# A change to a kernel

A Trainium2 kernel in raw Bass. Each change is traced through the code before it is run; then its result is given, and at the end why.

## The inputs

From the reference program:

~~~python
D_MODEL = 1024
BATCH = 1
SEQ = 256
DEPTH = 1
EPS = 1e-6
NEG_INF = -1e30
FORCE_BONUS = 1e4
NSA_HEADS = 8
NSA_KV_GROUPS = 2
NSA_HPG = NSA_HEADS // NSA_KV_GROUPS
NSA_HEAD_DIM = 64
CMP_BLOCK = 32
CMP_STRIDE = 16
CMP_HIDDEN = 128
SEL_BLOCK = 64
SEL_TOPK = 16
N_LOCAL_FORCED = 2
WINDOW = 512
SEL_Q_CHUNK = 64
Q_BLOCK = 128
MLA_HEADS = 8
MLA_Q_LORA = 256
MLA_KV_LORA = 128
MLA_NOPE_DIM = 64
MLA_ROPE_DIM = 32
MLA_V_DIM = 64
ROPE_THETA = 10000.0
PEER_HEADS = 8
PEER_N_KEYS = 128
PEER_N_EXPERTS = PEER_N_KEYS * PEER_N_KEYS
PEER_QUERY_DIM = 256
PEER_TOPK = 16
PEER_TOKEN_CHUNK = 256
NSA_Q_W = NSA_HEADS * NSA_HEAD_DIM
NSA_KV_W = NSA_KV_GROUPS * NSA_HEAD_DIM
NSA_GATE_W = 3 * NSA_HEADS
MLA_OUT_W = MLA_HEADS * MLA_V_DIM
IN_SPLITS = (NSA_Q_W, NSA_KV_W, NSA_KV_W, NSA_KV_W, NSA_KV_W, NSA_KV_W, NSA_KV_W, NSA_GATE_W,
             MLA_Q_LORA, MLA_KV_LORA, MLA_ROPE_DIM, D_MODEL, D_MODEL)
IN_WIDTH = sum(IN_SPLITS)
~~~

The reference program's inputs, by name, type and shape:

~~~text
x: float32 [1, 256, 1024]
positions: int32 [1, 256]
norm1_g: float32 [1, 1024]
w_in: float32 [1, 1024, 3768]
nsa_cmp_pos_k: float32 [1, 32, 64]
nsa_cmp_w1_k: float32 [1, 2048, 128]
nsa_cmp_w2_k: float32 [1, 128, 64]
nsa_cmp_pos_v: float32 [1, 32, 64]
nsa_cmp_w1_v: float32 [1, 2048, 128]
nsa_cmp_w2_v: float32 [1, 128, 64]
mla_q_norm_g: float32 [1, 256]
mla_kv_norm_g: float32 [1, 128]
mla_w_uq: float32 [1, 256, 768]
mla_w_ukv: float32 [1, 128, 1024]
w_branch_nsa: float32 [1, 512, 1024]
w_branch_mla: float32 [1, 512, 1024]
w_out: float32 [1, 1024, 1024]
norm2_g: float32 [1, 1024]
peer_w_query: float32 [1, 1024, 2048]
peer_sub_keys_1: float32 [1, 128, 128]
peer_sub_keys_2: float32 [1, 128, 128]
peer_expert_down: float32 [1, 16384, 1024]
peer_expert_up: float32 [1, 16384, 1024]
norm_f_g: float32 [1024]
~~~

## The kernel

This version passes the check below. Parts that the changes do not touch are left out, as marked.

~~~python
from contextlib import ExitStack
import numpy as np
import concourse.bass as bass
from concourse import mybir
F32 = mybir.dt.float32
U32 = mybir.dt.uint32
I32 = mybir.dt.int32
ALU = mybir.AluOpType
ACT = mybir.ActivationFunctionType
AXX = mybir.AxisListType.X
P = 128
DM = 1024
TOK = 256
NT = TOK // P
KC = DM // P
HD = 64
NH = 8
# ... lines 18 to 20 left out
NK = 128
TOP = 16
EPS = 1e-6
NEG = -1e30
LOWEST = -3e38
GELU_C = 0.044715
GELU_S = float(np.sqrt(2.0 / np.pi))
RING = 8
SLOTS = TOP
STEPS = 2 * NH
LAST = STEPS - 1
DIAGS = SLOTS
LAG = 5
PICKS = 4
# ... lines 35 to 37 left out
TAIL = STEPS * SLOTS - SLOTS - LAG
# ... lines 39 to 45 left out
        self.eng, self.sem, self.n, self.turn = eng, sem, 0, 0
    def link(self, ins):
        ins.then_inc(self.sem, 1)
        self.n += 1
        self.eng.wait_ge(self.sem, self.turn + self.n)
    def mark(self, ins):
        ins.then_inc(self.sem, 1)
        self.n += 1
    def wait(self):
        self.eng.wait_ge(self.sem, self.turn + self.n)
def bc(ap, dims):
    return bass.AP(ap.tensor, ap.offset, [list(ap.ap[0])] + [list(d) for d in dims])
# ... lines 58 to 64 left out
    slot = (TAIL + i // 2) % RING
    return False, slot, (TAIL + i // 2) // RING + 1 + turn
def block_program(nc, a, out):
    ctx = ExitStack()
    with ctx:
        def sb(name, words, dt=F32):
            return ctx.enter_context(nc.sbuf_tensor(name, [P, words], dt))
        def sem(name):
            return ctx.enter_context(nc.semaphore(name))
        region_q = sb("region_q", 16384)
        region_w = sb("region_w", 16384)
        x_sb = sb("x_sb", 2048)
# ... lines 77 to 87 stand in the diff
        o_mla1 = sb("o_mla1", 512)
        banks = [ctx.enter_context(nc.psum_tensor(f"bank{i}", [P, 512], F32)) for i in range(4)]
        xn_ps = ctx.enter_context(nc.psum_tensor("xn_ps", [P, DM], F32))
        banks += [xn_ps[:, 0:512], xn_ps[:, 512:DM]]
        banks += [ctx.enter_context(nc.psum_tensor(f"bank{i}", [P, 512], F32)) for i in (6, 7)]
        def view(t, at, *dims):
            n = int(np.prod(dims))
            v = t[:, at:at + n]
            if len(dims) == 2:
                return v.rearrange("p (a b) -> p a b", a=dims[0])
            if len(dims) == 3:
                return v.rearrange("p (a b c) -> p a b c", a=dims[0], b=dims[1])
            return v
        xs = view(x_sb, 0, 2, 1024)
        gt = view(gates, 0, 2, 2048)
        xTv = view(xT, 0, 8, 256)
        gfb = view(xT, 0, 1024)
        oTv = view(oT, 0, 8, 256)
# ... lines 106 to 108 left out
        at = [8192]
# ... lines 110 to 123 left out
        wq = view(region_q, 0, KC, 2048)
        wbn = view(region_w, 0, 4, 1024)
        wbm = view(region_w, 4096, 4, 1024)
        wo = view(region_w, 8192, KC, 1024)
        at[0] = 4096
# ... lines 129 to 144 left out
        pos_row = in_w(2, 16)
# ... lines 146 to 153 stand in the diff
            at[0] += int(np.prod(dims))
# ... lines 155 to 173 left out
        at[0] = 0
        q_tok = in_b(256)
        q_T = in_b(256)
        top_v = in_b(2, TOP)
        top_if = in_b(2, TOP)
        scrap = in_b(256)
        cand = in_b(256)
        scrap2 = in_b(256)
        hot = in_b(512)
        ts_v = in_b(TOP)
        ab_f = in_b(2, TOP)
        r12 = in_b(2, TOP)
        soft = [in_b(TOP) for _ in range(2)]
        hdn = in_b(TOP)
        gel = in_b(3, TOP)
# ... lines 189 to 195 stand in the diff
        chosen = [sb(f"chosen{b}", TOP, U32) for b in range(PICKS)]
        pos_i32 = sb("pos_i32", 2, I32)
# ... lines 198 to 200 left out
        g1_in = sem("g1_in")
# ... lines 202 to 207 stand in the diff
        rstd1, rstd_mla, rstd2, rstd3 = (sem(n) for n in ("rstd1", "rstd_mla", "rstd2", "rstd3"))
# ... lines 209 to 225 left out
        pt_mm, pt_cp, pv_mm, o_done = sem("pt_mm"), sem("pt_cp"), sem("pv_mm"), sem("o_done")
# ... lines 227 to 234 stand in the diff
        up_in = [sem(f"up_in{r}") for r in range(RING)]
        dn_used, up_used = sem("dn_used"), sem("up_used")
        poly_ready, tanh_ready, cof_ready, diag_ready = (sem(n) for n in ("poly_ready", "tanh_ready", "cof_ready", "diag_ready"))
        xn_in = sem("xn_in")
        hy_ready, ssq3, out_ready, out_sem = sem("hy_ready"), sem("ssq3"), sem("out_ready"), sem("out_sem")
        half_used, hg_ready, out_act = sem("half_used"), sem("hg_ready"), sem("out_act")
        own_pe = sem("own_pe")
        own_dve, own_act, own_pool = sem("own_dve"), sem("own_act"), sem("own_pool")
        UNITS = [(kind, t, j) for kind in ("sel", "win", "mla") for t in range(2) for j in range(4)]
# ... lines 244 to 257 left out
        def mg_bank(t, half):
            return ((4, 5), (0, 1))[t][half]
        def xt2_bank(t, half):
            return ((4, 5), (2, 3))[t][half]
        def wo_bank(t, half):
            return 2 + half
        def y_bank(t, n):
            return ((4, 6, 7, 5), (0, 1, 2, 3))[t][n]
        def tile_of(s):
            return s // NH
        def expert_bank(s, half):
# ... lines 269 to 280 stand in the diff
        block = ctx.enter_context(nc.Block())
        @block.sync
        def _(sp):
# ... lines 284 to 323 left out
            sp.wait_ge(pe_cp, 2)
            sp.wait_ge(vbd_ready, 1)
            sp.wait_ge(kc_cp, 1)
            sp.dma_start(wbm, a["wb_mla"].rearrange("(k p) n -> p k n", p=P)).then_inc(wbm_in, 16)
# ... lines 328 to 347 stand in the diff
            def rstd(dst, src, n):
                own.link(pool.tensor_scalar(out=dst, in0=src, scalar1=1.0 / n, scalar2=EPS, op0=ALU.mult, op1=ALU.add))
                return pool.tensor_tensor(out=dst, in0=dst, in1=stat[:, 63:64], op=ALU.pow)
# ... lines 351 to 397 left out
            def rstd_h(t):
# ... lines 399 to 405 stand in the diff
                    out=row, out_offset=None, in_=table,
# ... lines 407 to 417 stand in the diff
                if n >= TAIL + 2 * RING:
                    pool.wait_ge(up_used, n - 2 * RING + 1)
                elif low:
                    pool.wait_ge(dn_used, (STEPS - 1) * SLOTS + RING + slot + 1)
                elif n >= TAIL:
                    pool.wait_ge(up_used, TAIL - RING + (n - TAIL) // 2 + 1)
# ... lines 424 to 451 stand in the diff
            own.link(pool.tensor_scalar(out=stat[:, 27:28], in0=stat[:, 28:29], scalar1=stat[:, 25:26], scalar2=1.0 / DM,
                                        op0=ALU.add, op1=ALU.mult))
            pool.tensor_tensor(out=stat[:, 27:28], in0=stat[:, 27:28], in1=stat[:, 63:64], op=ALU.pow).then_inc(rstd3, 1)
        @block.scalar
        def _(act):
            own = Steps(act, own_act)
            def copy(out_, in_, scale=1.0):
                return act.activation(out_, in_, ACT.Copy, scale=scale)
# ... lines 460 to 519 left out
            for n, (kind, t, j) in enumerate(UNITS):
# ... lines 521 to 523 left out
                K = (t + 1) * P
# ... lines 525 to 535 left out
            for b in range(4):
                act.wait_ge(ot_mm, b + 1)
                t, part = b % 2, b // 2
                copy(oTv[:, 4 * part:4 * part + 4, tok_rows[t]], banks[b][:, :].rearrange("p (a b) -> p a b", a=4)).then_inc(ot_cp, 1)
            def mergedT_copy(t):
# ... lines 541 to 576 stand in the diff
                if s > 0:
                    act.wait_ge(up_used, (s - 1) * SLOTS + k + 1)
# ... lines 579 to 591 stand in the diff
            queryT_copy(2)
            gelu_tanh(0)
            for s in range(LAST):
                for k in range(SLOTS):
                    diagonal(k, s)
                if s == 0:
                    query_copy(3)
# ... lines 599 to 616 stand in the diff
                diagonal(k, LAST)
            for half in (1, 0):
                act.wait_ge(hy_ready, 3 - half)
                act.activation(gt[:, 1, cols[half]], xs[:, 1, cols[half]], ACT.Square,
# ... lines 621 to 627 stand in the diff
            link = own.link
            dve.wait_ge(x_in[0], 16)
            dve.tensor_tensor_reduce(out=gt[:, 0, DM:2 * DM], in0=xs[:, 0, :], in1=xs[:, 0, :], scale=1.0, scalar=0.0,
                                     op0=ALU.mult, op1=ALU.add, accum_out=stat[:, 0:1]).then_inc(ssq[0], 1)
# ... lines 632 to 766 left out
            for n in range(N + 3):
# ... lines 768 to 774 left out
                if n < N:
                    kind, t, j = UNITS[n]
                    K = (t + 1) * P
# ... lines 778 to 780 left out
                    for e, h in enumerate(heads(kind, j)):
                        bias = maskM[:, t * P:t * P + K] if kind == "mla" else biasN[:, h, t * P:t * P + K]
                        m = 4 * (n % 2) + e
                        dve.tensor_tensor_reduce(out=S_sb[n % 2][:, e, 0:K], in0=banks[e][:, 0:K], in1=bias,
                                                 scale=1.0, scalar=LOWEST, op0=ALU.add, op1=ALU.max, accum_out=mxs[:, m:m + 1]).then_inc(own_dve, 1)
# ... lines 786 to 788 left out
                    dve.tensor_scalar(out=mxs[:, m + 2:m + 4], in0=mxs[:, m:m + 2], scalar1=-1.0, scalar2=None, op0=ALU.mult).then_inc(s_max, 1)
# ... lines 790 to 824 stand in the diff
                yield
                own.wait()
# ... lines 827 to 835 left out
                own.wait()
# ... lines 837 to 842 stand in the diff
                                    banks[7][:, half * NK:(half + 1) * NK], scrap[:, half * NK:(half + 1) * NK])
                                   for half in range(2)])
                own.wait()
                dve.tensor_copy(top_if.rearrange("p a b -> p (a b)"), top_i[:, :]).then_inc(keys_read, 1)
# ... lines 847 to 849 left out
                own.wait()
                if p > 0:
# ... lines 852 to 858 stand in the diff
                own.wait()
                own.mark(dve.tensor_copy(ab_f.rearrange("p a b -> p (a b)"), ab_i[:, :]))
                yield
                own.wait()
                hot4 = hot.rearrange("p (h a b) -> p h a b", h=2, a=TOP)
# ... lines 864 to 876 left out
                dve.scalar_tensor_tensor(out=chosen[p % PICKS][:, :], in0=r12[:, 0, :], scalar=float(NK), in1=r12[:, 1, :],
                                         op0=ALU.mult, op1=ALU.add).then_inc(chosen_ready, 1)
                yield
            CHOOSE_TURNS = 15
            AHEAD = 7
# ... lines 882 to 898 stand in the diff
                    dve.wait_ge(diag_ready, (s - 1) * SLOTS)
                dve.tensor_tensor(out=cof[s % 2], in0=gel[:, 2, :], in1=soft[s % 2], op=ALU.mult).then_inc(cof_ready, 1)
            def add_y(t, half):
                part = xs[:, t, cols[half]]
                return dve.tensor_tensor(out=part, in0=part, in1=banks[2 * t + half][:, :], op=ALU.add)
            def add_row(k, at=slice(0, DM)):
                arrived, count = up_landed(LAST * SLOTS + k)
                dve.wait_ge(arrived, count)
                return dve.scalar_tensor_tensor(out=xs[:, 1, at], in0=up_row(LAST * SLOTS + k, at), scalar=cof[1][:, k:k + 1],
                                                in1=xs[:, 1, at], op0=ALU.mult, op1=ALU.add)
# ... lines 909 to 921 stand in the diff
                    dve.wait_ge(xn_in, 2 * tile_of(s) + 2)
                if s < 2:
                    picking = choose(s + 1)
                for k in range(SLOTS):
                    dot(k, s)
                    if s >= 2 and k == SLOTS - AHEAD:
# ... lines 928 to 939 stand in the diff
                        own.mark(add_y(0, 1))
                        own.wait()
# ... lines 942 to 946 left out
                coefficients(s)
# ... lines 948 to 954 stand in the diff
            dve.wait_ge(up_used, LAST * SLOTS + len(WEIGHED))
            link(add_y(1, 1))
            for k in HALVED[:-1]:
                link(add_row(k, cols[1]))
            add_row(HALVED[-1], cols[1]).then_inc(hy_ready, 1)
# ... lines 960 to 970 stand in the diff
            idn = ident[:, :]
            def mm(out_, lhsT, rhs, start=True, stop=True):
                return pe.matmul(out_, lhsT, rhs, start=start, stop=stop)
            own = Steps(pe, own_pe)
            def tr(out_, in_):
                return pe.transpose(out_, in_, idn)
# ... lines 977 to 1112 left out
            def scores(n):
                kind, t, j = UNITS[n]
                K = (t + 1) * P
# ... lines 1116 to 1171 left out
            for n in range(N + 3):
# ... lines 1173 to 1185 left out
                if n == N + 1:
# ... lines 1187 to 1229 stand in the diff
            def key_scores(p):
                pe.wait_ge(qt_cp, p + 1)
                if not isinstance(p, int) or p > 0:
                    pe.wait_ge(keys_read, p)
                for half in range(2):
                    last = mm(banks[7][:, half * P:(half + 1) * P], q_T[:, half * P:(half + 1) * P], skT[:, half * P:(half + 1) * P])
                last.then_inc(key_mm, 1)
# ... lines 1237 to 1252 left out
            pe.wait_ge(a_cp, 22)
# ... lines 1254 to 1280 stand in the diff
            pe.wait_ge(mg_cp, 4)
            def weigh_turn(t, k, s):
                pe.wait_ge(diag_ready, s * SLOTS + k + 1)
                pe.wait_ge(up_in[k % RING], (2 * s + k // RING + 1) * 16)
                for half in range(2):
                    last = mm(banks[2 * t + half][:, :], diag[:, k, :], ring_up[:, k % RING, cols[half]], False, False)
# ... lines 1287 to 1293 stand in the diff
            def step_turn(t, s, ask=None, ahead=0):
# ... lines 1295 to 1305 left out
            for k in range(SLOTS - 1):
# ... lines 1307 to 1317 left out
                if k == 12:
# ... lines 1319 to 1325 stand in the diff
            weigh(0, NH, start=True)
# ... lines 1327 to 1358 left out
~~~

## The check

Each version is built for the chip and then run in the instruction-level simulator with its race detector on. The run must end, and the outputs must be finite and agree with the reference within bounds. A version can fail by a data race, a semaphore race, a deadlock, NaN or inf, wrong values, a read of memory that it has not written, or a refusal by the build. The simulator fills memory that was never written with NaN and refuses most reads of bytes that still belong to an earlier tile.

## Change 1, to the kernel above

~~~diff
--- before.py
+++ after.py
@@ -77,11 +77,12 @@
         gates = sb("gates", 4096)
         xT = sb("xT", 2048)
         oT = sb("oT", 2048)
-        g2b = sb("g2b", 1024)
+        dn_spare = sb("dn_spare", 1024)
         pool_bd = sb("pool_bd", 6400)
         ident = sb("ident", 128)
         skT = sb("skT", 256)
         g1c = sb("g1c", 8)
+        g2c = sb("g2c", 8)
         gmc = sb("gmc", 3)
         stat = sb("stat", 64)
         io16 = sb("io16", 16)
@@ -146,8 +147,9 @@
         w2kd, w2v, hvrep = sb("w2kd", P)[:, :], sb("w2v", HD)[:, :], sb("hvrep", P)[:, :]
         cmpw = view(sb("cmpw", 320), 0, 5, 64)
         assert at[0] <= 16384
-        ring_dn = view(region_w, 0, RING, 1024)
-        ring_up = view(region_w, 8192, RING, 1024)
+        ring_dn = [gates[:, 0:1024], gates[:, 1024:2048], dn_spare[:, :], view(pool_bd, 5376, 1024)]
+        ring_dn += [view(region_w, 1024 * r, 1024) for r in range(4)]
+        ring_up = view(region_w, 4096, RING, 1024)
         at[0] = 0
         def in_b(*dims):
             v = view(pool_bd, at[0], *dims)
@@ -189,7 +191,7 @@
         cof = [in_b(TOP) for _ in range(2)]
         diag = in_b(DIAGS, P)
         d_stat = in_b(16)
-        assert at[0] <= 6400
+        assert at[0] <= 5376
         top_i = sb("top_i", 32, U32)
         pos_i = sb("pos_i", 16, U32)
         ab_i = sb("ab_i", 32, U32)
@@ -202,6 +204,7 @@
         vec_in, mla_w_in, cmp_w_in, g2_in, sk_sem, pos_in = (sem(n) for n in (
             "vec_in", "mla_w_in", "cmp_w_in", "g2_in", "sk_sem", "pos_in"))
         wbn_in, wbm_in, wo_in, wq_in, gf_in = (sem(n) for n in ("wbn_in", "wbm_in", "wo_in", "wq_in", "gf_in"))
+        wq01_in = sem("wq01_in")
         kk_in = sem("kk_in")
         id_ready, mask_ready, const_ready = sem("id_ready"), sem("mask_ready"), sem("const_ready")
         sk_mm, sk_cp = sem("sk_mm"), sem("sk_cp")
@@ -227,8 +230,9 @@
         ot_mm, ot_cp = sem("ot_mm"), sem("ot_cp")
         y_mm, y_used, merged = sem("y_mm"), sem("y_used"), sem("merged")
         mg_mm, mg_cp, wo_mm, h_ready = sem("mg_mm"), sem("mg_cp"), sem("wo_mm"), sem("h_ready")
-        ssq2, xt2_ready, xt2_mm, xt2_cp = sem("ssq2"), sem("xt2_ready"), sem("xt2_mm"), sem("xt2_cp")
+        ssq2, xt2_mm, xt2_cp, back_mm = sem("ssq2"), sem("xt2_mm"), sem("xt2_cp"), sem("back_mm")
         q_mm, q_cp, qt_mm, qt_cp, key_mm = (sem(n) for n in ("q_mm", "q_cp", "qt_mm", "qt_cp", "key_mm"))
+        qd_cp = sem("qd_cp")
         keys_read, top_ready, exp_ready, soft_ready = (sem(n) for n in ("keys_read", "top_ready", "exp_ready", "soft_ready"))
         chosen_ready = sem("chosen_ready")
         dn_in = [sem(f"dn_in{r}") for r in range(RING)]
@@ -269,12 +273,19 @@
             return 2 * tile_of(s) + half
         w_in = a["w_in"]
         tok_rows = [slice(t * P, (t + 1) * P) for t in range(2)]
-        def normed(t, half):
+        def mla_gate(t, half):
             return gt[:, t, DM + half * 512:DM + (half + 1) * 512]
+        xn1 = gt[:, 1, 0:DM]
+        def out1(half):
+            return gt[:, 1, DM + half * 512:DM + (half + 1) * 512]
+        first_qT = [banks[6][:, 0:P], banks[7][:, 256:256 + P]]
+        RSTD, GELU_C2, GELU_S1, HALF = 18, 36, 38, 40
+        def per_token(what, t):
+            return stat[:, what + t:what + t + 1]
         cols = [slice(half * 512, (half + 1) * 512) for half in range(2)]
         def up_row(n, at=slice(0, DM)):
             low, slot, _ = up_place(n)
-            return (ring_dn if low else ring_up)[:, slot, at]
+            return ring_dn[slot][:, at] if low else ring_up[:, slot, at]
         def up_landed(n):
             low, slot, count = up_place(n)
             return (dn_in if low else up_in)[slot], 16 * count
@@ -328,20 +339,22 @@
             sp.dma_start(wo, a["w_out"].rearrange("(k p) n -> p k n", p=P)).then_inc(wo_in, 16)
             sp.wait_ge(ot_cp, 4)
             sp.wait_ge(a_mm, CHUNK_UNITS[-1])
-            sp.dma_start(wq, a["w_query"].rearrange("(k p) n -> p k n", p=P)).then_inc(wq_in, 16)
+            query_columns = a["w_query"].rearrange("(k p) n -> p k n", p=P)
+            sp.dma_start(wq[:, :, 0:512], query_columns[:, :, 0:512]).then_inc(wq01_in, 16)
+            sp.dma_start(wq[:, :, 512:2048], query_columns[:, :, 512:2048]).then_inc(wq_in, 16)
             sp.wait_ge(wo_mm, 4)
             sp.dma_start(gfb, a["norm_f_g"].rearrange("(o n) -> o n", o=1).broadcast_to([P, DM])).then_inc(gf_in, 16)
             sp.wait_ge(out_ready, 1)
             sp.dma_start(out[tok_rows[0], :], xs[:, 0, :]).then_inc(out_sem, 16)
             for half in range(2):
                 sp.wait_ge((out_ready, out_act)[half], (2, 1)[half])
-                sp.dma_start(out[tok_rows[1], cols[half]], gt[:, 0, cols[half]]).then_inc(out_sem, 16)
+                sp.dma_start(out[tok_rows[1], cols[half]], out1(half)).then_inc(out_sem, 16)
             sp.wait_ge(out_sem, 48)
         @block.gpsimd
         def _(pool):
             own = Steps(pool, own_pool)
             pool.dma_start(g1c[:, :], a["norm1_g"].rearrange("o (k p) -> p (o k)", p=P), allow_slow_non_contiguous=True).then_inc(g1_in, 16)
-            pool.dma_start(g2b[:, :], a["norm2_g"].broadcast_to([P, DM])).then_inc(g2_in, 16)
+            pool.dma_start(g2c[:, :], a["norm2_g"].rearrange("o (k p) -> p (o k)", p=P), allow_slow_non_contiguous=True).then_inc(g2_in, 16)
             own.link(pool.memset(ident[:, :], 0.0))
             pool.affine_select(out=ident[:, :], in_=ident[:, :], compare_op=ALU.not_equal, fill=1.0, base=0,
                                pattern=[[-1, P]], channel_multiplier=1).then_inc(id_ready, 1)
@@ -399,7 +412,11 @@
                 pool.wait_ge(ssq2, 2 * t + 2)
                 own.link(pool.tensor_tensor(out=stat[:, 16 + t:17 + t], in0=stat[:, 32 + 2 * t:33 + 2 * t],
                                             in1=stat[:, 33 + 2 * t:34 + 2 * t], op=ALU.add))
-                rstd(stat[:, 18 + t:19 + t], stat[:, 16 + t:17 + t], DM).then_inc(rstd2, 1)
+                of_h = per_token(RSTD, t)
+                own.link(rstd(of_h, stat[:, 16 + t:17 + t], DM))
+                pool.tensor_scalar(out=per_token(GELU_C2, t), in0=of_h, scalar1=of_h, scalar2=GELU_C, op0=ALU.mult, op1=ALU.mult).then_inc(rstd2, 1)
+                pool.tensor_scalar(out=per_token(GELU_S1, t), in0=of_h, scalar1=GELU_S, scalar2=None, op0=ALU.mult).then_inc(rstd2, 1)
+                pool.tensor_scalar(out=per_token(HALF, t), in0=of_h, scalar1=0.5, scalar2=None, op0=ALU.mult).then_inc(rstd2, 1)
             rstd_h(0)
             def gather(row, arrived, table, k, s):
                 pool.indirect_dma_start(
@@ -407,11 +424,15 @@
                     in_offset=bass.IndirectOffsetOnAxis(ap=chosen[s % PICKS][:, k:k + 1], axis=0)).then_inc(arrived, 16)
             def down(n):
                 s, k = n // SLOTS, n % SLOTS
-                if k == 0:
-                    pool.wait_ge(chosen_ready, s + 1)
+                if n == 0:
+                    pool.wait_ge(chosen_ready, 1)
+                elif n == RING:
+                    pool.wait_ge(chosen_ready, 2)
+                elif k == 0:
+                    pool.wait_ge(chosen_ready, s + 2)
                 if n >= RING:
                     pool.wait_ge(dn_used, n - RING + 1)
-                gather(ring_dn[:, k % RING, :], dn_in[k % RING], a["expert_down"], k, s)
+                gather(ring_dn[k % RING], dn_in[k % RING], a["expert_down"], k, s)
             def up(n):
                 s, k = n // SLOTS, n % SLOTS
                 low, slot, turn = up_place(n)
@@ -424,28 +445,32 @@
                 elif n >= RING:
                     pool.wait_ge(up_used, n - RING + 1)
                 gather(up_row(n), up_landed(n)[0], a["expert_up"], k, s)
-            pool.wait_ge(y_mm, 6)
-            for n in range(SLOTS):
+            for n in range(14):
                 if n == RING // 2:
-                    pool.wait_ge(y_mm, 8)
+                    pool.wait_ge(y_mm, 6)
+                down(n)
+            pool.wait_ge(y_mm, 8)
+            for n in range(4):
+                up(n)
+                down(14 + n)
+            for n in range(18, 22):
                 down(n)
             pool.wait_ge(wo_mm, 4)
-            for n in range(LAG):
+            for n in range(4, RING):
                 up(n)
-                down(SLOTS + n)
-            for n in range(LAG, 2 * LAG):
-                up(n)
-                down(SLOTS + 2 * n - LAG)
-                down(SLOTS + 2 * n - LAG + 1)
-            for n in range(2 * LAG, STEPS * SLOTS):
+                down(18 + n)
+            done = 18 + RING
+            for n in range(RING, STEPS * SLOTS):
                 if n == SLOTS:
                     rstd_h(1)
                 if n == 10 * SLOTS:
                     pool.wait_ge(ssq3, 1)
                     rstd(stat[:, 26:27], stat[:, 24:25], DM).then_inc(rstd3, 1)
                 up(n)
-                if n + SLOTS + LAG < STEPS * SLOTS:
-                    down(n + SLOTS + LAG)
+                for _ in range(2):
+                    if done <= n + SLOTS + LAG and done < STEPS * SLOTS:
+                        down(done)
+                        done += 1
             pool.wait_ge(ssq3, 2)
             own.link(pool.tensor_scalar(out=stat[:, 25:26], in0=stat[:, 29:30], scalar1=DM * EPS, scalar2=None, op0=ALU.add))
             pool.wait_ge(ssq3, 3)
@@ -541,36 +566,45 @@
                 for half in range(2):
                     act.wait_ge(mg_mm, 2 * t + half + 1)
                     copy(xTv[:, 4 * half:4 * half + 4, tok_rows[t]],
-                         banks[mg_bank(t, half)][:, :].rearrange("p (a b) -> p a b", a=4)).then_inc(mg_cp, 1)
+                         banks[mg_bank(t, half)][:, :].rearrange("p (a b) -> p a b", a=4), 0.5).then_inc(mg_cp, 1)
             def square_h(t):
                 for half in range(2):
                     act.wait_ge(h_ready, 2 * t + half + 1)
                     at_sum = 32 + 2 * t + half
-                    act.activation(normed(t, half), xs[:, t, cols[half]], ACT.Square, accum_out=stat[:, at_sum:at_sum + 1]).then_inc(ssq2, 1)
-            def normedT_copy(t):
+                    act.activation(mla_gate(t, half), xs[:, t, cols[half]], ACT.Square, accum_out=stat[:, at_sum:at_sum + 1]).then_inc(ssq2, 1)
+            def scaledT_copy(t):
+                act.wait_ge(g2_in, 16)
                 for half in range(2):
                     act.wait_ge(xt2_mm, 2 * t + half + 1)
-                    copy(oTv[:, 4 * half:4 * half + 4, tok_rows[t]],
-                         banks[xt2_bank(t, half)][:, :].rearrange("p (a b) -> p a b", a=4)).then_inc(xt2_cp, 1)
-            def fill_xn(t):
-                for half in range(2):
-                    if t == 0:
-                        act.wait_ge(xt2_cp, 2)
-                    else:
-                        act.wait_ge(dn_used, NH * SLOTS)
-                    copy(xn_ps[:, cols[half]], normed(t, half)).then_inc(xn_in, 1)
+                    for k in range(4):
+                        last = copy(oTv[:, 4 * half + k, tok_rows[t]], banks[xt2_bank(t, half)][:, k * P:(k + 1) * P],
+                                    g2c[:, 4 * half + k:4 * half + k + 1])
+                    last.then_inc(xt2_cp, 1)
+            def back_copy():
+                for half in range(2):
+                    act.wait_ge(back_mm, half + 1)
+                    own.mark(copy(xn1[:, cols[half]], banks[xt2_bank(1, half)][:, :]))
+            def fill_xn1():
+                own.wait()
+                act.wait_ge(dn_used, NH * SLOTS)
+                for half in range(2):
+                    copy(xn_ps[:, cols[half]], xn1[:, cols[half]]).then_inc(xn_in, 1)
+            def first_query_copy():
+                act.wait_ge(q_mm, 1)
+                copy(q_T[:, 0:P], first_qT[0]).then_inc(qt_cp, 1)
             def query_copy(p):
-                act.wait_ge(q_mm, p + 1)
+                act.wait_ge(q_mm, p + 2)
                 copy(q_tok, banks[6][:, 0:256]).then_inc(q_cp, 1)
             def queryT_copy(p):
-                act.wait_ge(qt_mm, p + 1)
+                act.wait_ge(qt_mm, p)
                 copy(q_T, banks[6][:, 256:512]).then_inc(qt_cp, 1)
             def softmax_exp(p):
                 act.wait_ge(top_ready, p + 1)
-                act.activation(soft[p % 2], ts_v, ACT.Exp, bias=d_stat[:, 0:1], accum_out=d_stat[:, 1:2]).then_inc(exp_ready, 1)
+                act.activation(soft[p % 2], ts_v, ACT.Exp, bias=d_stat[:, 0:1], scale=per_token(RSTD, tile_of(p)),
+                               accum_out=d_stat[:, 1:2]).then_inc(exp_ready, 1)
             def gelu_tanh(s):
                 act.wait_ge(poly_ready, s + 1)
-                act.activation(gel[:, 1, :], gel[:, 0, :], ACT.Tanh, scale=GELU_S).then_inc(tanh_ready, 1)
+                act.activation(gel[:, 1, :], gel[:, 0, :], ACT.Tanh, scale=per_token(GELU_S1, tile_of(s))).then_inc(tanh_ready, 1)
             def diagonal(k, s):
                 if k == 0:
                     act.wait_ge(cof_ready, s + 1)
@@ -579,13 +613,10 @@
                 act.activation(diag[:, k, :], ident[:, :], ACT.Copy, scale=cof[s % 2][:, k:k + 1]).then_inc(diag_ready, 1)
             mergedT_copy(0)
             square_h(0)
-            normedT_copy(0)
-            query_copy(0)
-            queryT_copy(0)
-            fill_xn(0)
-            softmax_exp(0)
+            first_query_copy()
             query_copy(1)
             queryT_copy(1)
+            softmax_exp(0)
             mergedT_copy(1)
             softmax_exp(1)
             query_copy(2)
@@ -599,18 +630,20 @@
                     queryT_copy(3)
                     square_h(1)
                 if s == NH - 4:
-                    normedT_copy(1)
+                    scaledT_copy(1)
                 if s == NH + 1:
                     act.wait_ge(hy_ready, 1)
-                    act.activation(gt[:, 0, 0:DM], xs[:, 0, :], ACT.Square, accum_out=stat[:, 24:25]).then_inc(ssq3, 1)
+                    act.activation(gt[:, 1, 0:DM], xs[:, 0, :], ACT.Square, accum_out=stat[:, 24:25]).then_inc(ssq3, 1)
                 if s + 2 < STEPS:
                     softmax_exp(s + 2)
                 if s + 4 < STEPS:
                     query_copy(s + 4)
                     queryT_copy(s + 4)
+                if s == NH - 4:
+                    back_copy()
                 gelu_tanh(s + 1)
                 if s + 1 == NH - 1:
-                    fill_xn(1)
+                    fill_xn1()
             for k in WEIGHED:
                 diagonal(k, LAST)
             for nth, k in enumerate(HALVED):
@@ -621,7 +654,7 @@
                                accum_out=stat[:, 28 + half:29 + half]).then_inc(ssq3, 1)
             act.wait_ge(hg_ready, 1)
             act.wait_ge(rstd3, 2)
-            copy(gt[:, 0, cols[1]], gt[:, 0, cols[1]], stat[:, 27:28]).then_inc(out_act, 1)
+            copy(out1(1), out1(1), stat[:, 27:28]).then_inc(out_act, 1)
         @block.vector
         def _(dve):
             own = Steps(dve, own_dve)
@@ -790,35 +823,33 @@
                 if n >= 6 and (n - 6) % 4 == 0:
                     combine((n - 6) // 4)
             dve.wait_ge(a_cp, 22)
-            for t in range(2):
-                link(dve.tensor_scalar(out=gt[:, t, :], in0=gt[:, t, :], scalar1=0.5, scalar2=0.5, op0=ALU.mult, op1=ALU.add))
             def gated(t, n):
                 dve.wait_ge(y_mm, 4 * t + n + 1)
                 part = gt[:, t, n * 512:(n + 1) * 512]
-                dve.tensor_tensor(out=part, in0=part, in1=banks[y_bank(t, n)][:, :], op=ALU.mult).then_inc(y_used, 1)
+                dve.scalar_tensor_tensor(out=part, in0=part, scalar=1.0, in1=banks[y_bank(t, n)][:, :], op0=ALU.add,
+                                         op1=ALU.mult).then_inc(y_used, 1)
             def merge(t, half):
                 dve.wait_ge(y_used, 4 * t + half + 3)
                 part = gt[:, t, cols[half]]
-                dve.tensor_tensor(out=part, in0=part, in1=normed(t, half), op=ALU.add).then_inc(merged, 1)
-            def residual(t):
-                for half in range(2):
-                    dve.wait_ge(wo_mm, 2 * t + half + 1)
-                    part = xs[:, t, cols[half]]
-                    dve.tensor_tensor(out=part, in0=part, in1=banks[wo_bank(t, half)][:, :], op=ALU.add).then_inc(h_ready, 1)
-            def norm2(t):
-                dve.wait_ge(rstd2, t + 1)
-                for half in range(2):
-                    dve.scalar_tensor_tensor(out=normed(t, half), in0=xs[:, t, cols[half]], scalar=stat[:, 18 + t:19 + t],
-                                             in1=g2b[:, cols[half]], op0=ALU.mult, op1=ALU.mult).then_inc(xt2_ready, 1)
+                dve.tensor_tensor(out=part, in0=part, in1=mla_gate(t, half), op=ALU.add).then_inc(merged, 1)
+            def residual(t, half):
+                dve.wait_ge(wo_mm, 2 * t + half + 1)
+                part = xs[:, t, cols[half]]
+                dve.tensor_tensor(out=part, in0=part, in1=banks[wo_bank(t, half)][:, :], op=ALU.add).then_inc(h_ready, 1)
+            def scaledT_copy(half):
+                dve.wait_ge(xt2_mm, half + 1)
+                dve.tensor_tensor(out=oTv[:, 4 * half:4 * half + 4, tok_rows[0]],
+                                  in0=banks[xt2_bank(0, half)][:, :].rearrange("p (a b) -> p a b", a=4),
+                                  in1=bc(g2c[:, 4 * half:4 * half + 1], [[1, 4], [0, P]]), op=ALU.mult).then_inc(xt2_cp, 1)
             for n in range(3):
                 gated(0, n)
             merge(0, 0)
             gated(0, 3)
             merge(0, 1)
             dve.wait_ge(g2_in, 16)
-            residual(0)
-            norm2(0)
-            gated(1, 0)
+            for half in range(2):
+                residual(0, half)
+                scaledT_copy(half)
             def top16(*searches):
                 for values, index, src, scratch in searches:
                     own.mark(dve.max(values[:, 0:8], src))
@@ -837,6 +868,63 @@
                 for values, index, src, scratch in searches:
                     own.mark(dve.max_index(index[:, 8:16], values[:, 8:16], scratch))
                 yield
+            def highest(p):
+                t = tile_of(p)
+                dve.wait_ge(rstd2, 3 * t + 3)
+                dve.tensor_scalar(out=d_stat[:, 0:1], in0=ts_v[:, 0:1], scalar1=-1.0, scalar2=per_token(RSTD, t),
+                                  op0=ALU.mult, op1=ALU.mult).then_inc(top_ready, 1)
+            def decode(ranks, shift):
+                n = 1 << shift
+                ab3 = [v.rearrange("p (a b) -> p a b", a=2)[:, :, ranks] for v in (ab_i[:, :], ab_f.rearrange("p a b -> p (a b)"))]
+                own.mark(dve.tensor_scalar(out=ab_i[:, ranks], in0=pos_i[:, ranks], scalar1=shift, scalar2=None, op0=ALU.logical_shift_right))
+                own.mark(dve.tensor_scalar(out=ab_i[:, TOP + ranks.start:TOP + ranks.stop], in0=pos_i[:, ranks], scalar1=n - 1, scalar2=None,
+                                           op0=ALU.bitwise_and))
+                own.wait()
+                link(dve.tensor_copy(ab3[1], ab3[0]))
+                hot4 = hot[:, 0:2 * 8 * n].rearrange("p (h a b) -> p h a b", h=2, a=8)
+                link(dve.tensor_tensor(out=hot4, in0=bc(ab_f[:, 0, ranks.start:ranks.start + 1], [[TOP, 2], [1, 8], [0, n]]),
+                                       in1=bc(io16[:, 0:1], [[0, 2], [0, 8], [1, n]]), op=ALU.is_equal))
+                link(dve.tensor_tensor(out=hot4, in0=hot4, in1=bc(top_if[:, 0, 0:1], [[TOP, 2], [0, 8], [1, n]]), op=ALU.mult))
+                link(dve.tensor_reduce(out=r12[:, :, ranks], in_=hot4, axis=AXX, op=ALU.add))
+                dve.scalar_tensor_tensor(out=chosen[0][:, ranks], in0=r12[:, 0, ranks], scalar=float(NK), in1=r12[:, 1, ranks],
+                                         op0=ALU.mult, op1=ALU.add).then_inc(chosen_ready, 1)
+            def choose_first():
+                best, rest = slice(0, 8), slice(8, 16)
+                keys = [banks[7][:, half * NK:(half + 1) * NK] for half in range(2)]
+                left = [scrap[:, half * NK:(half + 1) * NK] for half in range(2)]
+                index = [top_i[:, half * TOP:(half + 1) * TOP] for half in range(2)]
+                top_i3 = top_i[:, :].rearrange("p (a b) -> p a b", a=2)
+                dve.wait_ge(key_mm, 1)
+                for half in range(2):
+                    own.mark(dve.max(top_v[:, half, best], keys[half]))
+                own.wait()
+                few = cand[:, 0:64]
+                own.mark(dve.tensor_tensor(out=few.rearrange("p (a b) -> p a b", a=8), in0=bc(top_v[:, 0, 0:1], [[1, 8], [0, 8]]),
+                                           in1=bc(top_v[:, 1, 0:1], [[0, 8], [1, 8]]), op=ALU.add))
+                for half in range(2):
+                    own.mark(dve.max_index(index[half][:, best], top_v[:, half, best], keys[half]))
+                own.wait()
+                own.mark(dve.tensor_copy(top_if[:, :, best], top_i3[:, :, best]))
+                link(dve.max(ts_v[:, best], few))
+                link(dve.max_index(pos_i[:, best], ts_v[:, best], few))
+                decode(best, 3)
+                for half in range(2):
+                    own.mark(dve.match_replace(left[half], top_v[:, half, best], keys[half], LOWEST))
+                own.wait()
+                for half in range(2):
+                    own.mark(dve.max(top_v[:, half, rest], left[half]))
+                own.wait()
+                for half in range(2):
+                    own.mark(dve.max_index(index[half][:, rest], top_v[:, half, rest], left[half]))
+                link(dve.tensor_tensor(out=cand.rearrange("p (a b) -> p a b", a=TOP), in0=bc(top_v[:, 0, 0:1], [[1, TOP], [0, TOP]]),
+                                       in1=bc(top_v[:, 1, 0:1], [[0, TOP], [1, TOP]]), op=ALU.add))
+                dve.tensor_copy(top_if[:, :, rest], top_i3[:, :, rest]).then_inc(keys_read, 1)
+                link(dve.match_replace(scrap2, ts_v[:, best], cand, LOWEST))
+                link(dve.max(ts_v[:, rest], scrap2))
+                highest(0)
+                link(dve.max_index(pos_i[:, rest], ts_v[:, rest], scrap2))
+                dve.wait_ge(keys_read, 1)
+                decode(rest, 4)
             def choose(p):
                 dve.wait_ge(key_mm, p + 1)
                 yield from top16(*[(top_v[:, half, :], top_i[:, half * TOP:(half + 1) * TOP],
@@ -852,7 +940,7 @@
                     dve.wait_ge(exp_ready, p)
                 yield from top16((ts_v, pos_i, cand, scrap2))
                 own.wait()
-                dve.tensor_scalar(out=d_stat[:, 0:1], in0=ts_v[:, 0:1], scalar1=-1.0, scalar2=None, op0=ALU.mult).then_inc(top_ready, 1)
+                highest(p)
                 own.mark(dve.tensor_scalar(out=ab_i[:, 0:TOP], in0=pos_i[:, :], scalar1=4, scalar2=None, op0=ALU.logical_shift_right))
                 own.mark(dve.tensor_scalar(out=ab_i[:, TOP:2 * TOP], in0=pos_i[:, :], scalar1=15, scalar2=None, op0=ALU.bitwise_and))
                 yield
@@ -882,17 +970,17 @@
             def softmax(p):
                 dve.wait_ge(exp_ready, p + 1)
                 link(dve.reciprocal(d_stat[:, 2:3], d_stat[:, 1:2]))
-                link(dve.tensor_scalar(out=soft[p % 2], in0=soft[p % 2], scalar1=d_stat[:, 2:3], scalar2=0.5, op0=ALU.mult, op1=ALU.mult))
+                link(dve.tensor_scalar(out=soft[p % 2], in0=soft[p % 2], scalar1=d_stat[:, 2:3],
+                                       scalar2=per_token(HALF, tile_of(p)), op0=ALU.mult, op1=ALU.mult))
             def dot(k, s):
                 dve.wait_ge(dn_in[k % RING], (2 * s + k // RING + 1) * 16)
-                row = ring_dn[:, k % RING, :]
+                row = ring_dn[k % RING]
                 dve.tensor_tensor_reduce(out=row, in0=xn_ps[:, :], in1=row, scale=1.0, scalar=0.0,
                                          op0=ALU.mult, op1=ALU.add, accum_out=hdn[:, k:k + 1]).then_inc(dn_used, 1)
             def coefficients(s):
                 dve.wait_ge(dn_used, (s + 1) * SLOTS)
-                link(dve.tensor_tensor(out=gel[:, 0, :], in0=hdn, in1=hdn, op=ALU.mult))
-                link(dve.tensor_scalar(out=gel[:, 0, :], in0=gel[:, 0, :], scalar1=GELU_C, scalar2=1.0, op0=ALU.mult, op1=ALU.add))
-                dve.tensor_tensor(out=gel[:, 0, :], in0=gel[:, 0, :], in1=hdn, op=ALU.mult).then_inc(poly_ready, 1)
+                link(dve.scalar_tensor_tensor(out=gel[:, 0, :], in0=hdn, scalar=per_token(GELU_C2, tile_of(s)), in1=hdn, op0=ALU.mult, op1=ALU.mult))
+                dve.scalar_tensor_tensor(out=gel[:, 0, :], in0=gel[:, 0, :], scalar=1.0, in1=hdn, op0=ALU.add, op1=ALU.mult).then_inc(poly_ready, 1)
                 dve.wait_ge(tanh_ready, s + 1)
                 link(dve.scalar_tensor_tensor(out=gel[:, 2, :], in0=gel[:, 1, :], scalar=1.0, in1=hdn, op0=ALU.add, op1=ALU.mult))
                 if s >= 2:
@@ -909,13 +997,12 @@
             def norm_f(t, at=slice(0, DM)):
                 dve.scalar_tensor_tensor(out=xs[:, t, at], in0=xs[:, t, at], scalar=stat[:, 26 + t:27 + t], in1=gfb[:, at],
                                          op0=ALU.mult, op1=ALU.mult).then_inc(out_ready, 1)
-            for _ in choose(0):
-                pass
+            dve.wait_ge(q_mm, 2)
+            dve.tensor_copy(q_T[:, P:2 * P], first_qT[1]).then_inc(qd_cp, 1)
+            choose_first()
+            for n in range(2):
+                gated(1, n)
             softmax(0)
-            for n in range(1, 4):
-                gated(1, n)
-            for half in range(2):
-                merge(1, half)
             picking = None
             for s in range(STEPS):
                 if tile_of(s) != tile_of(s - 1) or s == 0:
@@ -928,12 +1015,13 @@
                         picking = choose(s + 2) if s + 2 < STEPS else None
                     if s == 1 and k == SLOTS - AHEAD:
                         picking = choose(3)
-                    if picking is not None and (s > 0 or k > 0):
+                    if s == 0 and k in (2, 4):
+                        gated(1, k // 2 + 1)
+                        merge(1, k // 2 - 1)
+                    if picking is not None and (s > 0 or k > 2):
                         next(picking, None)
-                        if s < 2 and k < CHOOSE_TURNS // 2 + 2 - s:
+                        if s < 2 and k < CHOOSE_TURNS // 2 + 4 - 3 * s:
                             next(picking, None)
-                    if s == 2 and k == 8:
-                        norm2(1)
                     if s == NH + 1 and k == 8:
                         dve.wait_ge(up_used, NH * SLOTS)
                         own.mark(add_y(0, 0))
@@ -948,7 +1036,8 @@
                 if s + 1 < STEPS:
                     softmax(s + 1)
                 if s == 0:
-                    residual(1)
+                    for half in range(2):
+                        residual(1, half)
             dve.wait_ge(cof_ready, LAST + 1)
             for k in ADDED:
                 link(add_row(k))
@@ -960,11 +1049,11 @@
             dve.wait_ge(half_used, 1)
             add_y(1, 0).then_inc(hy_ready, 1)
             dve.wait_ge(hy_ready, 2)
-            dve.tensor_tensor(out=gt[:, 0, cols[1]], in0=xs[:, 1, cols[1]], in1=gfb[:, cols[1]], op=ALU.mult).then_inc(hg_ready, 1)
+            dve.tensor_tensor(out=out1(1), in0=xs[:, 1, cols[1]], in1=gfb[:, cols[1]], op=ALU.mult).then_inc(hg_ready, 1)
             dve.wait_ge(hy_ready, 3)
-            link(dve.tensor_tensor(out=gt[:, 0, cols[0]], in0=xs[:, 1, cols[0]], in1=gfb[:, cols[0]], op=ALU.mult))
+            link(dve.tensor_tensor(out=out1(0), in0=xs[:, 1, cols[0]], in1=gfb[:, cols[0]], op=ALU.mult))
             dve.wait_ge(rstd3, 2)
-            dve.tensor_scalar(out=gt[:, 0, cols[0]], in0=gt[:, 0, cols[0]], scalar1=stat[:, 27:28], scalar2=None,
+            dve.tensor_scalar(out=out1(0), in0=out1(0), scalar1=stat[:, 27:28], scalar2=None,
                               op0=ALU.mult).then_inc(out_ready, 1)
         @block.tensor
         def _(pe):
@@ -1187,43 +1276,56 @@
                     outputT(1)
                     pe.wait_ge(pt_cp, N - 1)
                     outputT(2)
-            def branch(t, n):
+            def branch_part(t, n, ks):
                 part, half = n // 2, n % 2
-                pe.wait_ge(ot_cp, 2 * part + t + 1)
-                for k in range(4):
+                for k in ks:
                     last = mm(banks[y_bank(t, n)][:, :], oTv[:, 4 * part + k, tok_rows[t]],
                               (wbn, wbm)[part][:, k, half * 512:(half + 1) * 512], k == 0, k == 3)
-                last.then_inc(y_mm, 1)
-            def mergedT(t):
-                for half in range(2):
-                    pe.wait_ge(merged, 2 * t + half + 1)
+                if 3 in ks:
+                    last.then_inc(y_mm, 1)
+            def branch(t, n):
+                pe.wait_ge(ot_cp, 2 * (n // 2) + t + 1)
+                branch_part(t, n, range(4))
+            def mergedT(t, half):
+                pe.wait_ge(merged, 2 * t + half + 1)
+                for k in range(4):
+                    last = tr(banks[mg_bank(t, half)][:, k * P:(k + 1) * P], gt[:, t, (4 * half + k) * P:(4 * half + k + 1) * P])
+                last.then_inc(mg_mm, 1)
+            def w_out_part(t, half, ks):
+                pe.wait_ge(mg_cp, 2 * t + max(ks) // 4 + 1)
+                for k in ks:
+                    last = mm(banks[wo_bank(t, half)][:, :], xTv[:, k, tok_rows[t]], wo[:, k, half * 512:(half + 1) * 512], k == 0, k == KC - 1)
+                if KC - 1 in ks:
+                    last.then_inc(wo_mm, 1)
+            def hiddenT(t, half):
+                pe.wait_ge(h_ready, 2 * t + half + 1)
+                for k in range(4):
+                    last = tr(banks[xt2_bank(t, half)][:, k * P:(k + 1) * P], xs[:, t, (4 * half + k) * P:(4 * half + k + 1) * P])
+                last.then_inc(xt2_mm, 1)
+            def back(t, signal):
+                pe.wait_ge(xt2_cp, 2 * t + 2)
+                for half in range(2):
                     for k in range(4):
-                        last = tr(banks[mg_bank(t, half)][:, k * P:(k + 1) * P], gt[:, t, (4 * half + k) * P:(4 * half + k + 1) * P])
-                    last.then_inc(mg_mm, 1)
-            def w_out(t):
-                pe.wait_ge(mg_cp, 2 * t + 2)
-                for half in range(2):
-                    for k in range(KC):
-                        last = mm(banks[wo_bank(t, half)][:, :], xTv[:, k, tok_rows[t]], wo[:, k, half * 512:(half + 1) * 512], k == 0, k == KC - 1)
-                    last.then_inc(wo_mm, 1)
-            def normedT(t):
-                for half in range(2):
-                    pe.wait_ge(xt2_ready, 2 * t + half + 1)
-                    for k in range(4):
-                        last = tr(banks[xt2_bank(t, half)][:, k * P:(k + 1) * P],
-                                  gt[:, t, DM + (4 * half + k) * P:DM + (4 * half + k + 1) * P])
-                    last.then_inc(xt2_mm, 1)
+                        last = tr(banks[xt2_bank(t, half)][:, k * P:(k + 1) * P], oTv[:, 4 * half + k, tok_rows[t]])
+                    last.then_inc(signal, 1)
+            def first_query(d, half):
+                pe.wait_ge(xt2_cp, half + 1)
+                for k in range(4 * half, 4 * half + 4):
+                    last = mm(first_qT[d], wq[:, k, d * P:(d + 1) * P], oTv[:, k, tok_rows[0]], k == 0, k == KC - 1)
+                if half == 1:
+                    last.then_inc(q_mm, 1)
             def query(p):
                 t, head = tile_of(p), p % NH
-                if p > 0:
-                    pe.wait_ge(q_cp, p)
+                if p == 1:
+                    pe.wait_ge(qt_cp, 1)
+                else:
+                    pe.wait_ge(q_cp, p - 1)
                 for k in range(KC):
                     last = mm(banks[6][:, 0:256], oTv[:, k, tok_rows[t]], wq[:, k, head * 256:(head + 1) * 256], k == 0, k == KC - 1)
                 last.then_inc(q_mm, 1)
             def queryT(p):
-                pe.wait_ge(q_cp, p + 1)
-                if not isinstance(p, int) or p > 0:
-                    pe.wait_ge(qt_cp, p)
+                pe.wait_ge(q_cp, p)
+                pe.wait_ge(qt_cp, p)
                 for half in range(2):
                     last = tr(banks[6][:, 256 + half * P:256 + (half + 1) * P], q_tok[:, half * P:(half + 1) * P])
                 last.then_inc(qt_mm, 1)
@@ -1254,27 +1356,44 @@
             branch(0, 0)
             pe.wait_ge(pt_cp, N)
             outputT(3)
-            for n in range(1, 4):
-                branch(0, n)
-            mergedT(0)
+            branch(0, 1)
+            branch(0, 2)
+            pe.wait_ge(ot_cp, 3)
+            branch_part(0, 3, range(2))
+            mergedT(0, 0)
+            branch_part(0, 3, range(2, 4))
             pe.wait_ge(wo_in, 16)
-            w_out(0)
+            for half in range(2):
+                w_out_part(0, half, range(4))
+                if half == 0:
+                    mergedT(0, 1)
+            w_out_part(0, 0, range(4, 8))
+            w_out_part(0, 1, range(4, 6))
+            hiddenT(0, 0)
+            w_out_part(0, 1, range(6, 8))
+            pe.wait_ge(wq01_in, 16)
+            first_query(0, 0)
+            hiddenT(0, 1)
+            first_query(1, 0)
+            first_query(0, 1)
+            first_query(1, 1)
+            pe.wait_ge(qd_cp, 1)
+            key_scores(0)
+            back(0, xn_in)
             branch(1, 0)
-            normedT(0)
-            pe.wait_ge(xt2_cp, 2)
+            branch(1, 1)
+            query(1)
+            branch(1, 2)
+            queryT(1)
+            branch(1, 3)
+            key_scores(1)
+            for half in range(2):
+                mergedT(1, half)
+            pe.wait_ge(y_used, 8)
+            for ks in (range(4), range(4, 8)):
+                for half in range(2):
+                    w_out_part(1, half, ks)
             pe.wait_ge(wq_in, 16)
-            query(0)
-            queryT(0)
-            key_scores(0)
-            pe.wait_ge(h_ready, 2)
-            for n in range(1, 4):
-                branch(1, n)
-            query(1)
-            queryT(1)
-            mergedT(1)
-            key_scores(1)
-            pe.wait_ge(y_used, 8)
-            w_out(1)
             query(2)
             queryT(2)
             key_scores(2)
@@ -1287,7 +1406,7 @@
                 last.then_inc(up_used, 1)
             def query_turn(t, head, p):
                 pe.wait_ge(xt2_cp, 2 * t + 2)
-                pe.wait_ge(q_cp, p)
+                pe.wait_ge(q_cp, p - 1)
                 for k in range(KC):
                     last = mm(banks[6][:, 0:256], oTv[:, k, tok_rows[t]], wq[:, k, bass.ds(head * 256, 256)], k == 0, k == KC - 1)
                 last.then_inc(q_mm, 1)
@@ -1319,7 +1438,9 @@
                     key_scores(4)
             with pe.Fori(1, 4) as i:
                 step_turn(0, i, ask=0, ahead=-1)
-            normedT(1)
+            for half in range(2):
+                hiddenT(1, half)
+            back(1, back_mm)
             with pe.Fori(4, NH) as i:
                 step_turn(0, i, ask=1, ahead=-1)
             weigh(SLOTS - 1, NH - 1, stop=(0, 1))
~~~

### Trace

1. The diff in order.
- Memory: `g2b` becomes `dn_spare`, and `g2c` is added. `ring_dn` becomes a list: gates 0:1024, gates 1024:2048, `dn_spare`, pool_bd 5376:6400 and region_w 0:4096. `ring_up` moves to region_w 4096:12288.
- Semaphores: `wq01_in`, `back_mm` and `qd_cp` are added, and `xt2_ready` is dropped.
- Helpers: `first_qT` lies in banks 6 and 7. Stat columns 18, 36, 38 and 40 hold per-token scales.
- SP: the `w_query` load is split and the output staging moves to `gt[:, 1]`.
- Pool: `g2c` load, three `rstd2` increments per tile, new gather prologue and new `down` waits.
- ACT: 0.5 in `mergedT_copy`, `scaledT_copy`, `back_copy`, `fill_xn1` and shifted query counts.
- DVE: gating by (g+1), residual per half, `choose_first`, scaled softmax and gelu.
- PE: split branches and w_out, `hiddenT`, `back`, `first_query`; after steps 1 to 3 come `hiddenT(1, half)` and `back(1, back_mm)`.

2. Space. Does in_b fit 5376? q_tok and q_T 512, top_v and top_if 64, three 256-word buffers 768, hot 512, ts_v 16, ab_f and r12 64, soft 32, hdn 16, gel 48, cof 32, diag 2048, d_stat 16: total 4128 words. The new assert holds and slot 3 is disjoint from all of these.

3. Do early gathers overwrite live weights? Slots 0 and 1 cover `gt[:, 0]`. `chosen_ready` 1 follows key scores, which follow w_out(0), so the merged rows have been read. ACT's junk write by `square_h(0)` is ordered by `pool.wait_ge(ssq2, 2 * t + 2)`. Slots 4..7 cover wbn, last used by branch(1, 1), the sixth `y_mm`; the wait at n = 4 is for 6. Up slots 0..3 cover wbm and wait `y_mm` 8. Up slots 4..7 cover wo chunks 0..3 and wait `wo_mm` 4. All are ordered.

4. Prologue counts. Down 0..13, then up 0..3 with down 14..17, down 18..21, up 4..7 with down 22..25; `done = 18 + RING` = 26 matches. Down(16) waits `chosen_ready` 3: two increments from `choose_first`, one from choose(1). Choose(1) starts at k = 3 with two turns for k = 3..10, 16 turns, enough for 15. The dots through k = 10 need only down 0..10, already issued.

5. Banks of the first query. `first_query(0, ·)` accumulates in bank 6 and `first_query(1, ·)` in bank 7, so neither start clears the other's bits. `q_mm` becomes 1 and 2. ACT copies bank 6 after 1, DVE bank 7 after 2, and `pe.wait_ge(qd_cp, 1)` precedes key_scores(0) in bank 7. Query(1) makes `q_mm` 3, matching `q_mm, p + 2`. Its `q_cp` is 1, and queryT(1) waits 1. Query(2) waits `q_cp` 1. The shifted counts agree.

6. First tile's transposes. hiddenT(0) writes banks 4 and 5 after the merged transposes were copied. DVE's `scaledT_copy(half)` gives `xt2_cp` 2, and back(0) then writes the same banks, which are `xn_ps`, and raises `xn_in` to 2. No ACT dependency stands in this chain. DVE reads one PSUM tensor per instruction here, as the Trainium skill's PSUM page requires. The tile-0 path closes.

7. Second merge. DVE does gated(1, 2) and merge(1, 0) at k = 2, gated(1, 3) and merge(1, 1) at k = 4. Merge(1, 0) needs `y_used` 7, reached by three tile-1 gates. Key_scores(1) precedes mergedT(1) on PE and needs only `keys_read` 1. `pe.wait_ge(y_used, 8)` protects banks 2 and 3. This stretch can run.

8. Does back(1) make PE and ACT wait on each other? Its first line is `pe.wait_ge(xt2_cp, 2 * t + 2)`, so 4. Increments 3 and 4 come from ACT's `scaledT_copy(1)`, which stands under `if s == NH - 4`, s = 4, after the whole loop `for k in range(SLOTS): diagonal(k, s)`.

9. What does ACT need to get there? For s > 0 `diagonal` does `act.wait_ge(up_used, (s - 1) * SLOTS + k + 1)`. At s = 4, k = 0 this is 49; at k = 8, 57; at k = 15 it is 48 + 16 = 64.

10. How far has PE gone at back(1)? Each weigh increments `up_used` once. The step-0 loop is `for k in range(SLOTS - 1)`, 15 weighs. `with pe.Fori(1, 4)` runs steps 1, 2 and 3 with `ahead=-1`, 16 each. The total is 15 + 48 = 63. The body of `step_turn` is left out, but the tail confirms the lag: after Fori(4, NH) comes `weigh(SLOTS - 1, NH - 1, stop=(0, 1))`. Tile 0 totals 15 + 7·16 + 1 = 128 = NH·SLOTS. So weigh(15, 3), number 64, is the first turn of iteration 4, after back(1).

11. The cycle follows. PE stands in back(1) waiting `xt2_cp` 4 with `up_used` at 63. ACT stands in diagonal(15, 4) waiting `up_used` 64, before scaledT_copy(1). `xt2_cp` is 2. DVE's scaledT_copy serves only tok_rows[0], and nothing else on PE can run past the wait. The old `normedT(1)` waited only `xt2_ready` from DVE, raised by `norm2(1)` in DVE's step 2 and not behind `diagonal(15, 4)`, so the lag of one was harmless there. ACT and PE sequences are in order, so no schedule escapes it.

12. Could the stop come earlier? hiddenT(1) waits `h_ready` 3 and 4, set by DVE's residual(1, half) at the end of step 0. The rstd2 counts 3 and 6 match the three Pool increments per tile, and `of_h` is linked before its readers. ACT's three pointer scales are ordered through `top_ready`. None stops the run earlier. Later places, such as back_copy into `gt[:, 1, 0:DM]` and its use by fill_xn1, are not reached.

13. Weighing. Memory reuse and the first choice appear ordered. The cycle at step 4 is certain from the printed counts, apart from the unseen body of `step_turn`, whose total is fixed by the tail weigh. The forecast is a deadlock: PE on `xt2_cp` 4, ACT on `up_used` 64, then DVE and Pool behind them.

Verdict before the run: it deadlocks (chance of passing: 5 in 100).

### Result

The version deadlocked.

~~~text
DeadlockException: Deadlock detected!
simulate(): machine quiescent with 32 timeline(s) still parked — deadlock:
  core 0 I-1038: parked on SemWait { wait: SyncWait { sync_type: semaphore, id: 211, ant_name: Some("up_used"), wait_mode: sem_ge_imm, wait_value: Some(64), wait_reg: None }, receive_overhead_ns: 8 }
  core 0 I-117: parked on SemWait { wait: SyncWait { sync_type: semaphore, id: 219, ant_name: Some("out_ready"), wait_mode: sem_ge_imm, wait_value: Some(1), wait_reg: None }, receive_overhead_ns: 0 }
  core 0 I-2861: parked on SemWait { wait: SyncWait { sync_type: semaphore, id: 211, ant_name: Some("up_used"), wait_mode: sem_ge_imm, wait_value: Some(64), wait_reg: None }, receive_overhead_ns: 8 }
  core 0 I-4362: parked on SemWait { wait: SyncWait { sync_type: semaphore, id: 198, ant_name: Some("dn_in4"), wait_mode: sem_ge_imm, wait_value: Some(192), wait_reg: None }, receive_overhead_ns: 7 }
[cut]
~~~

## Trying a fix

Step 11 found this. The parked `up_used` 64 fits ACT's `diagonal(15, 4)` and also Pool's `up(71)`, whose delay withholds down 92, hence DVE's `dn_in4` 192. The repair must serve `xt2_cp` 4 before ACT's step 4, but after `queryT_copy(7)`, which PE's step 3 likely needs.

~~~diff
--- before.py
+++ after.py
@@ -630,6 +630,4 @@
                     queryT_copy(3)
                     square_h(1)
-                if s == NH - 4:
-                    scaledT_copy(1)
                 if s == NH + 1:
                     act.wait_ge(hy_ready, 1)
@@ -640,4 +638,6 @@
                     query_copy(s + 4)
                     queryT_copy(s + 4)
+                if s == NH - 5:
+                    scaledT_copy(1)
                 if s == NH - 4:
                     back_copy()
~~~

At s = 3 ACT's diagonals need only `up_used` 48. They supply every diagonal up to weigh 63, so `hiddenT(1, half)` can follow and `back(1, back_mm)` gets its count. The copy now delays `gelu_tanh(4)`, which DVE needs only at the end of step 4; gathers up to that point need no more than 63 weighs. The left-out body of `step_turn` and faults in the second tile, hidden until now, remain the risk. Chance of passing: 80 in 100.

The patched version passed the check.

The run confirms that the deadlock is gone with `scaledT_copy(1)` at the end of s = 3; no chip ran the patched version. "before ACT's step 4" is stricter than the code: diagonals 0 to 14 of step 4 need at most `up_used` 63, so by these counts directly before `diagonal(15, 4)` would also do. The patch gives up their overlap with weighs up to 63. That PE's step 3 needs `queryT_copy(7)` was inferred from left-out lines.

## Why change 1 failed

For a wait to end, its signal must not stand behind work that the waiting engine has yet to issue. The rule comes from the code's two in-order streams, with the Trainium skill giving ScalarE a strict FIFO queue and naming unsatisfiable waits as a cause of hangs. Before the change `normedT(1)` waited only on DVE's `xt2_ready`, which `norm2(1)` raised in DVE's step 2 and which hung on nothing behind ACT's `diagonal(15, 4)`, so no ACT wait closed a cycle there. A chip would hang too (not run).

The trace in hindsight. The forecast was right, by the true cause; steps 8 to 11 decided it. Three side statements are false. Step 6, "No ACT dependency stands in this chain": before `back(0, xn_in)` PE runs `key_scores(0)`, whose `pe.wait_ge(qt_cp, p + 1)` needs ACT's `first_query_copy`; it is harmless. Step 12, "ACT's three pointer scales are ordered through `top_ready`": of the scales the change adds on ACT, RSTD and GELU_S1 go that way; `g2c` is ordered by `act.wait_ge(g2_in, 16)`. Step 7, "needs only `keys_read` 1": `key_scores(1)` also waits for `qt_cp` 2, from ACT's `queryT_copy(1)`; this too is harmless. Step 10 rested on the left-out body of `step_turn`, inferred from the tail weigh; the message's wait for 64 and the pass of the patched version agree with it.

To carry over. When a change adds a wait to an engine's stream, count how far that stream has got there, and check that the signal does not depend, directly or through other engines, on work that stands behind the new wait.
